# A change to a kernel

A Trainium2 kernel in Tile. Each change is traced through the code before it is run; then its result is given, and at the end why.

## The inputs

From the reference program:

~~~python
D_MODEL = 1024
BATCH = 1
SEQ = 1024
DEPTH = 2
GRID_W = 64
CTX_LEN = 256
EPS = 1e-6
POOL_WINDOWS = (2, 4, 8, 16)
POOL_GROUP = D_MODEL // 16
POOL_WIDTH = len(POOL_WINDOWS) * POOL_GROUP
DIFF_HEAD_DIM = 64
DIFF_V_DIM = 2 * DIFF_HEAD_DIM
DIFF_HEADS = (D_MODEL - POOL_WIDTH) // DIFF_V_DIM
DIFF_WIDTH = DIFF_HEADS * DIFF_V_DIM
QK_WIDTH = DIFF_HEADS * 2 * DIFF_HEAD_DIM
EVEN_IN_WIDTH = POOL_WIDTH + 2 * QK_WIDTH + DIFF_WIDTH
SPLIT_IDX = [POOL_WIDTH, POOL_WIDTH + QK_WIDTH, POOL_WIDTH + 2 * QK_WIDTH]
KV_START = POOL_WIDTH + QK_WIDTH
Q_BLOCK = 128
ROPE_THETA = 10000.0
ROPE_AXIS_PAIRS = DIFF_HEAD_DIM // 4
CHUNK = 128
SG_WIDTH = 2 * D_MODEL
SG_GROUPS = 8
SG_GROUP_DIM = SG_WIDTH // SG_GROUPS
FFN_HIDDEN = 4 * D_MODEL
kernel_name = 'hybrid_pool_diffattn_sgmlp_prefix_dit'
_first_inputs = setup_inputs
_narrow_inputs = setup_inputs
~~~

The reference program's inputs, by name, type and shape:

~~~text
x: float32 [1, 1024, 1024]
c: float32 [1, 1024]
ctx: float32 [1, 256, 1024]
c_ctx: float32 [1024]
ada_w: float32 [2, 1024, 6144]
ada_b: float32 [2, 6144]
norm_mix_g: float32 [2, 1024]
norm_ffn_g: float32 [2, 1024]
ffn_w1: float32 [2, 1024, 4096]
ffn_w2: float32 [2, 4096, 1024]
ev_w_in: float32 [1, 1024, 2560]
ev_w_out: float32 [1, 1024, 1024]
pool_w: float32 [1, 4, 64, 64]
pool_scale: float32 [1, 256]
q_norm_g: float32 [1, 64]
k_norm_g: float32 [1, 64]
lam_q1: float32 [1, 64]
lam_k1: float32 [1, 64]
lam_q2: float32 [1, 64]
lam_k2: float32 [1, 64]
sub_norm_g: float32 [1, 128]
od_w_in: float32 [1, 1024, 4096]
sg_ln_g: float32 [1, 2048]
sg_ln_b: float32 [1, 2048]
sg_w: float32 [1, 8, 128, 128]
sg_b: float32 [1, 8, 128]
od_w_out: float32 [1, 2048, 1024]
~~~

## The kernel

This version passes the check below. Parts that the changes do not touch are left out, as marked.

~~~python
from contextlib import ExitStack, contextmanager
import numpy as np
import concourse.bass as bass
import concourse.tile as tile
from concourse import mybir
from concourse.masks import make_identity
F32 = mybir.dt.float32
F32R = mybir.dt.float32r
AF = mybir.ActivationFunctionType
ALU = mybir.AluOpType
AX = mybir.AxisListType
PSUM = bass.MemoryType.PSUM
DRAM = bass.MemoryType.DRAM
P = 128
D = 1024
SEQ = 1024
CTX = 256
NK = SEQ + CTX
HEADS = 6
FF = 4096
EPS = 1e-6
LAM_INIT = 0.2
NT = SEQ // P
KT = D // P
POOL_WIDTH = 256
QK = 768
SGW = 2048
class Net:
    def __init__(self, tc, ins, out, stop=None, dumps=None):
        self.tc, self.nc, self.i, self.out = tc, tc.nc, ins, out
        self.stop, self.dumps = stop, dumps or {}
        self.n = 0
        self.pend = []
        self.w1_pre = []
        E = mybir.EngineType
        self.pin_engines = (E.PE, E.Activation, E.DVE, E.Pool)
        self.pe_pool = (E.PE, E.Pool)
        self.last_pin = {}
    def group(self, fn):
        fn()
        ready = []
        for p in self.pend:
            p[0] -= 1
            if p[0] <= 0:
                ready.append(p)
        self.pend = [p for p in self.pend if p[0] > 0]
        for p in ready:
            p[1]()
    def later(self, fn, delay=1):
        self.pend.append([delay, fn])
    def flush(self):
        while self.pend:
            self.group(lambda: None)
    def name(self, s):
        self.n += 1
        return f"{s}_{self.n}"
    def w_tile(self, shape):
        return self.wpool.tile(shape, F32R, tag="w", name=self.name("w"))
    def stage(self, shape):
        return self.spool.tile(shape, F32, tag="s", name=self.name("s"))
    def xt(self, shape, dt=F32):
        return self.xpool.tile(shape, dt, tag="x", name=self.name("x"))
    def ps(self, shape):
        return self.pspool.tile(shape, F32, tag="mm", bufs=self.n_mm, name=self.name("ps"))
    def tr(self, shape):
        return self.pspool.tile(shape, F32, tag="tr", bufs=self.n_tr, name=self.name("tr"))
    def small(self, shape, tag, bufs=4):
        return self.smalls.tile(shape, F32, tag=tag, bufs=bufs, name=self.name(tag))
    def split(self, hi, lo, src):
        nc = self.nc
        nc.scalar.copy(out=hi, in_=src)
        nc.vector.tensor_sub(lo, src, hi.bitcast(F32))
    def load_split(self, src, shape, scale=None, mk=None):
        nc = self.nc
        mk = mk or self.w_tile
        raw = self.stage(shape)
        nc.sync.dma_start(out=raw, in_=src)
        if scale is not None:
            nc.vector.tensor_mul(raw, raw, scale)
        hi, lo = mk(shape), mk(shape)
        self.split(hi, lo, raw)
        return hi, lo
    def mm3(self, ps, a, b, first, last, more=False):
        nc = self.nc
        (ah, al), (bh, bl) = a, b
        nc.tensor.matmul(ps, ah, bh, start=first, stop=False, skip_group_check=more)
        nc.tensor.matmul(ps, ah, bl, start=False, stop=False, skip_group_check=more)
        nc.tensor.matmul(ps, al, bh, start=False, stop=last, skip_group_check=more)
    def ada_row(self, l, part):
        return self.ad_d[l, 2 * part:2 * part + 2, :].rearrange("(o a) n -> o (a n)", o=1).broadcast_to([P, 1024])
    def row_tile(self, src=None):
        t = self.rpool.tile([P, 1024], F32, tag="row", name=self.name("row"))
        if src is not None:
            self.nc.scalar.dma_start(out=t, in_=src)
        return t
    def rows_mod(self, gain, l, sh, sc):
        a = self.row_tile(self.ada_row(l, sc))
        b = self.row_tile(self.ada_row(l, sh))
        g = self.stage([P, 1024])
        self.nc.scalar.dma_start(out=g, in_=gain.broadcast_to([P, 1024]))
        self.nc.vector.scalar_tensor_tensor(out=a, in0=a, scalar=1.0, in1=g, op0=ALU.add, op1=ALU.mult)
        return a, b
    def ada_gen(self, l, g, mk, ahead=False):
        nc = self.nc
        bias = self.stage([P, 512])
# ... lines 106 to 110 left out
        for k in range(KT):
            ts = []
            for hf in range(2):
                t = mk([P, 1024])
                c0 = g * 2048 + hf * 1024
                nc.sync.dma_start(out=t, in_=self.i["ada_w"][l, k * P:(k + 1) * P, c0:c0 + 1024])
# ... lines 117 to 129 left out
        if not ahead:
            yield
    def ada_all(self, items, mk):
        for l, g in items:
            yield from self.ada_gen(l, g, mk, True)
    def ada_tile(self, shape):
        return self.rpool.tile(shape, F32, tag="row", name=self.name("ad"))
    def rstd(self, ss, scale, n=1, tag="rstd"):
        nc = self.nc
        r = self.small([P, n], tag)
        nc.scalar.activation(r, ss, AF.Sqrt, bias=self.eps, scale=scale)
        nc.vector.reciprocal(out=r, in_=r)
        return r
    def norm_tile(self, X, t, a, b, H, delay=2):
# ... lines 144 to 152 left out
        nc.vector.scalar_tensor_tensor(out=h, in0=xt, scalar=r, in1=a, op0=ALU.mult, op1=ALU.mult)
        (nc.gpsimd if t < NT - 1 else nc.vector).tensor_add(h, h, b)
        def trans():
            for g in range(2):
                ps = self.tr([P, 4, P])
                for k in range(4):
                    nc.tensor.transpose(out=ps[:, k, :], in_=h[:, (g * 4 + k) * P:(g * 4 + k + 1) * P], identity=self.ident)
                dh = H[0][g][:, :, t0:t0 + P]
                dl = H[1][g][:, :, t0:t0 + P]
                nc.scalar.copy(out=dh, in_=ps)
                nc.vector.tensor_sub(dl, ps, dh.bitcast(F32))
        self.later(trans, delay)
    def build(self):
        tc, nc = self.tc, self.nc
        with ExitStack() as es:
            self.es = es
            E = es.enter_context
            pool = lambda name, bufs=1, **kw: E(tc.tile_pool(name=name, bufs=bufs, **kw))
            self.const = pool("const")
            self.mv = self.const.tile([P, NT, 2], F32, name="mv")
            self.lnr = self.const.tile([P, NT], F32, name="lnr")
# ... lines 174 to 179 left out
            self.qt_d = self.dram.tile([HEADS, 2, 2, 64, SEQ], F32, name="qt_d")
            self.kt_d = self.dram.tile([HEADS, 2, 2, 64, 2, NK], F32, name="kt_d")
            self.v_d = self.dram.tile([HEADS, P, NK], F32, name="v_d")
            self.ad_d = self.dram.tile([2, 12, 512], F32, name="ad_d")
            self.hid_d = self.dram.tile([FF // 256, P, 2, SEQ], F32, name="hid_d")
            self.x_d = self.dram.tile([NT, P, D], F32, name="x_d")
            self.vv_d = self.dram.tile([NT, 4, P, 512], F32, name="vv_d")
            with ExitStack() as e1:
                self.n_mm, self.n_tr = 4, 4
                self.pspool = e1.enter_context(tc.tile_pool(name="ps1", bufs=4, space=PSUM, reuse_waits="tile"))
# ... lines 190 to 200 left out
            self.pspool = E(tc.tile_pool(name="ps3", bufs=4, space=PSUM, reuse_waits="tile"))
            self.h0 = E(tc.tile_pool(name="h0", bufs=1, reuse_waits="tile"))
            H, X = self.phase3()
# ... lines 204 to 206 left out
            H, X = self.ffn(0, H, self.next_l1)
# ... lines 208 to 211 left out
            H, X = self.layer1(H)
# ... lines 213 to 216 left out
    def dump(self):
        nc = self.nc
        for nm, d in self.dumps.items():
            if nm in self.__dict__:
                s = self.__dict__[nm]
                if isinstance(s, list):
                    for i, t in enumerate(s):
                        nc.sync.dma_start(out=d[i], in_=t.bitcast(F32) if t.dtype == F32R else t)
                else:
                    nc.sync.dma_start(out=d, in_=s)
    def new_h(self, c):
        p = self.h0 if c == 0 else self.h1
        return tuple([p.tile([P, 4, 512], F32R, tag=nm, bufs=2, name=self.name(nm)) for _ in range(2)] for nm in ("hh", "hl"))
    @staticmethod
    def hk(H, c, k):
        return H[c][0][k // 4][:, k % 4, :], H[c][1][k // 4][:, k % 4, :]
    def phase01(self):
        tc, nc, I = self.tc, self.nc, self.i
        const = self.const
        self.ident = const.tile([P, P], F32, name="ident")
        make_identity(nc, self.ident)
        self.eps = const.tile([P, 1], F32, name="eps")
# ... lines 239 to 246 left out
        self.cstat = const.tile([P, KT, 32], F32, name="cstat")
        nc.gpsimd.memset(self.cstat, 0.0)
        nc.vector.tensor_copy(out=self.cstat[:, :, 0:2], in_=ps[:, 0:16].rearrange("p (a k) -> p k a", a=2))
        gcol = const.tile([P, KT], F32, name="gcol")
        nc.vector.tensor_copy(out=gcol, in_=ps[:, 16:24])
        with ExitStack() as es:
            hp = es.enter_context(tc.tile_pool(name="p1h", bufs=1))
            H = [(hp.tile([P, KT, 512], F32R, name=f"hh{c}"), hp.tile([P, KT, 512], F32R, name=f"hl{c}")) for c in range(2)]
            XT = {}
            def xhat(src, key, t, n):
                x = self.xt([P, D])
                nc.sync.dma_start(out=x, in_=src[t * P:(t + 1) * P, :])
                def go():
                    ss = self.small([P, 1], "ss")
                    sq = self.stage([P, D])
                    nc.scalar.activation(sq, x, AF.Square, accum_out=ss)
                    r = self.rstd(ss, 1.0 / D)
                    nc.vector.tensor_scalar_mul(x, x, r)
                    o = (t * P) % n
                    for g in range(2):
                        ps = self.tr([P, 4, P])
                        for k in range(4):
                            nc.tensor.transpose(out=ps[:, k, :], in_=x[:, (g * 4 + k) * P:(g * 4 + k + 1) * P], identity=self.ident)
                        for k2 in range(2):
                            kk = g * 2 + k2 if n == 512 else g
                            dst = XT[key][kk]
                            d = dst[:, :, o:o + P] if n == 512 else dst[:, 2 * k2:2 * k2 + 2, o:o + P]
                            if k2:
                                nc.scalar.copy(out=d, in_=ps[:, 2 * k2:2 * k2 + 2, :])
                            else:
                                nc.vector.tensor_copy(out=d, in_=ps[:, 2 * k2:2 * k2 + 2, :])
                return go
            for c in range(2):
                XT[c] = [self.wpool.tile([P, 2, 512], F32, tag="w", name=self.name("xT")) for _ in range(4)]
            XT[2] = [self.wpool.tile([P, 4, CTX], F32, tag="w", name=self.name("xTc")) for _ in range(2)]
            gos = [xhat(I["x"][0], t // 4, t, 512) for t in range(8)]
            with tc.tile_pool(name="ada0", bufs=4, reuse_waits="tile") as ap:
                for _ in self.ada_gen(0, 0, lambda s: ap.tile(s, F32, tag="ad", name=self.name("ad"))):
                    if gos:
                        gos.pop(0)()
            R = self.R0
            er = ExitStack()
            cp = er.enter_context(tc.tile_pool(name="p1c", bufs=1, reuse_waits="tile", side="right"))
            wx = er.enter_context(tc.tile_pool(name="p1w", bufs=5, reuse_waits="tile", side="right"))
            tp = es.enter_context(tc.tile_pool(name="p1t", bufs=2, reuse_waits="tile"))
            HC = (cp.tile([P, KT, CTX], F32R, name="hch"), cp.tile([P, KT, CTX], F32R, name="hcl"))
            w0 = self.head_weights(0, wx)
            gos = [xhat(I["ctx"][0], 2, t, CTX) for t in range(2)]
            ps = self.tr([P, 4, P])
            for i in range(4):
                nc.tensor.transpose(out=ps[:, i, :], in_=R[:, i * P:(i + 1) * P], identity=self.ident)
            pv = ps.rearrange("p i (j r) -> p j i r", r=32)
            A = const.tile([P, 2, KT], F32, name="acol")
            B = const.tile([P, 2, KT], F32, name="bcol")
            g2 = gcol.rearrange("p (j i) -> p j i", j=2)
            for off in range(2):
                nc.vector.scalar_tensor_tensor(out=A[:, off].rearrange("p (j i) -> p j i", j=2), in0=pv[:, 2:4, :, off], scalar=1.0,
                                               in1=g2, op0=ALU.add, op1=ALU.mult)
                nc.vector.tensor_copy(out=B[:, off].rearrange("p (j i) -> p j i", j=2), in_=pv[:, 0:2, :, off])
            def hchunk(key, dst, n, off):
                for k in range(KT):
                    src = XT[key][k // 2][:, k % 2, :] if n == 512 else XT[key][k // 4][:, k % 4, :]
                    nc.gpsimd.tensor_scalar(src, src, A[:, off, k:k + 1], B[:, off, k:k + 1], op0=ALU.mult, op1=ALU.add)
                    self.split(dst[0][:, k, :], dst[1][:, k, :], src)
            hchunk(0, H[0], 512, 0)
            hchunk(1, H[1], 512, 0)
            self.rope_tables()
            ad = self.ada_all(((0, 1), (0, 2)), self.ada_tile)
            for h in range(HEADS):
                if h == HEADS - 2:
                    self.pool_branch(H)
                wt = w0 if h == 0 else self.head_weights(h, None if h == HEADS - 1 else wx)
                lat, ctx = self.in_head(h, H, HC, tp, wt, ad if h > 0 else iter(()))
                if h < HEADS - 1:
                    lat(0)
                    if h == 0:
                        for g in gos:
                            g()
                        hchunk(2, HC, CTX, 1)
                        self.misc_consts()
                    lat(1)
                    ctx()
                else:
                    ctx()
                    er.close()
                    self.es_ha = ExitStack()
                    self.ha = self.es_ha.enter_context(tc.tile_pool(name="ha", bufs=1, reuse_waits="tile", side="right"))
                    self.hd = {}
                    for _ in self.head_load(0, self.ha, self.hd):
                        pass
                    lat(0)
                    lat(1)
            for _ in ad:
                pass
            self.flush()
    def misc_consts(self):
        nc, I, const = self.nc, self.i, self.const
        vrow = self.stage([P, P])[0:11]
        nc.scalar.dma_start(out=vrow[0:2], in_=I["pool_scale"].rearrange("o (k p) -> (o k) p", p=P))
        nc.scalar.dma_start(out=vrow[2:3], in_=I["sub_norm_g"])
        nc.scalar.dma_start(out=vrow[3:11], in_=I["sg_b"].rearrange("o k p -> (o k) p"))
        ps = self.tr([P, 11])
        nc.tensor.transpose(out=ps, in_=vrow, identity=self.ident[:11, :11])
        self.vcol = const.tile([P, 11], F32, name="vcol")
        nc.vector.tensor_copy(out=self.vcol, in_=ps)
        self.gsub = const.tile([P, 1], F32, name="gsub")
        nc.vector.tensor_scalar_mul(self.gsub, self.vcol[:, 2:3], 1.0 - LAM_INIT)
        lt = self.stage([P, 4, 64])
        for j, nm in enumerate(("lam_q1", "lam_q2", "lam_k1", "lam_k2")):
            nc.scalar.dma_start(out=lt[:, j, :], in_=I[nm].broadcast_to([P, 64]))
        nc.vector.tensor_mul(lt[:, 0:2, :], lt[:, 0:2, :], lt[:, 2:4, :])
        ls = const.tile([P, 2], F32, name="ls")
        nc.vector.tensor_reduce(ls, lt[:, 0:2, :], axis=AX.X, op=ALU.add)
        nc.scalar.activation(ls, ls, AF.Exp)
        self.nlam = const.tile([P, 1], F32, name="nlam")
        nc.vector.tensor_sub(self.nlam, ls[:, 1:2], ls[:, 0:1])
        nc.vector.tensor_scalar(self.nlam, self.nlam, -LAM_INIT, None, op0=ALU.add)
    def rope_tables(self):
        nc, I = self.nc, self.i
        gq = self.const.tile([P, 2, 64], F32, name="gq")
        nc.scalar.dma_start(out=gq[:, 0, :], in_=I["q_norm_g"].broadcast_to([P, 64]))
        nc.scalar.dma_start(out=gq[:, 1, :], in_=I["k_norm_g"].broadcast_to([P, 64]))
        self.gk = gq[:, 1, :]
        gs = self.xt([P, 2, 64])
        nc.vector.tensor_scalar_mul(gs[:, 0, :], gq[:, 0, :], 0.125)
        nc.vector.tensor_copy(out=gs[:, 1, :], in_=gq[:, 1, :])
        base = self.stage([P, 2, NT, 64])
        nc.sync.dma_start(out=base[:, 0], in_=I["rope_a"])
        nc.sync.dma_start(out=base[:, 1], in_=I["rope_b"])
        self.ra = self.xt([P, NT, 2, 64])
        self.rb = self.xt([P, NT, 2, 64])
        b2 = base.rearrange("p a t (i two) -> p a t i two", two=2)
        g2 = gs.rearrange("p s (i two) -> p s i two", two=2)
        rb = self.rb.rearrange("p t s (i two) -> p t s i two", two=2)
        for s in range(2):
            nc.vector.tensor_mul(self.ra[:, :, s, :], base[:, 0], gs[:, s, :].unsqueeze(1).broadcast_to([P, NT, 64]))
            for e in range(2):
                nc.vector.tensor_mul(rb[:, :, s, :, e], b2[:, 1, :, :, e],
                                     g2[:, s, :, 1 - e].unsqueeze(1).broadcast_to([P, NT, 32]))
    def qk_norm(self, ps, n, tp):
        nc = self.nc
        sq = tp.tile([P, n * 64], F32, tag="sq", bufs=1, name=self.name("sq"))
        nc.scalar.activation(sq, ps, AF.Square)
        ss = self.small([P, 4], "ssq")
        nc.vector.tensor_reduce(ss[:, :n], sq.rearrange("p (n d) -> p n d", d=64), axis=AX.X, op=ALU.add)
        r = self.rstd(ss[:, :n], 1.0 / 64, n=n, tag=f"rq{n}")
        qn = tp.tile([P, n, 64], F32, tag="qn", name=self.name("qn"))
        nc.vector.tensor_mul(qn, ps.rearrange("p (n d) -> p n d", d=64), r.unsqueeze(2).broadcast_to([P, n, 64]))
        return qn
    def head_weights(self, h, wx):
        nc = self.nc
        wt = []
        src = self.i["ev_w_in"][0][:, POOL_WIDTH:].rearrange("(k p) (s e) -> p k s e", p=P, s=3)
        sh = [P, 2, 3 * P]
        for kk in range(4):
            raw = self.stage([P, 2, 3, P])
            for k2 in range(2):
                nc.sync.dma_start(out=raw[:, k2], in_=src[:, 2 * kk + k2, :, h * P:(h + 1) * P])
            mk = lambda: wx.tile(sh, F32R, tag="wx", name=self.name("wx")) if wx else self.w_tile(sh)
            hi = mk() if kk == 0 else self.w_tile(sh)
            lo = mk()
            self.split(hi, lo, raw.rearrange("p k s e -> p k (s e)"))
            wt.append((hi, lo))
        return wt
    def in_head(self, h, H, HC, tp, wt, ad):
        nc = self.nc
        def tok(c, i, st):
            t = c * 4 + i
            ps = self.ps([P, 384])
            def main():
                for k in range(KT):
                    hi, lo = wt[k // 2]
                    self.mm3(ps, (H[c][0][:, k, i * P:(i + 1) * P], H[c][1][:, k, i * P:(i + 1) * P]),
                             (hi[:, k % 2, :], lo[:, k % 2, :]), k == 0, k == KT - 1)
            self.group(main)
            qn = self.qk_norm(ps[:, 0:256], 4, tp)
            nc.scalar.copy(out=st["vo"][:, i, :], in_=ps[:, 256:384])
            m1 = tp.tile([P, 2, 2, 64], F32, tag="m1", name=self.name("m1"))
            m2 = tp.tile([P, 2, 2, 64], F32, tag="m2", bufs=1, name=self.name("m2"))
            q4 = qn.rearrange("p (s c) d -> p s c d", s=2)
            nc.gpsimd.tensor_mul(m1, q4, self.ra[:, t].unsqueeze(2).broadcast_to([P, 2, 2, 64]))
            q5 = q4.rearrange("p s c (i two) -> p s c i two", two=2)
            m5 = m2.rearrange("p s c (i two) -> p s c i two", two=2)
            rb = self.rb[:, t].rearrange("p s (i two) -> p s i two", two=2)
            for e in range(2):
                nc.vector.tensor_mul(m5[:, :, :, :, e], q5[:, :, :, :, 1 - e],
                                     rb[:, :, :, e].unsqueeze(2).broadcast_to([P, 2, 2, 32]))
            nc.gpsimd.tensor_add(m1, m1, m2)
            mf = m1.rearrange("p s c d -> p (s c d)")
            def trans():
                if i == 0:
                    st["q"], st["k"] = self.tr([P, 4, P]), self.tr([P, 4, P])
                nc.tensor.transpose(out=st["q"][:, i, :], in_=mf[:, 0:P], identity=self.ident)
                nc.tensor.transpose(out=st["k"][:, i, :], in_=mf[:, P:2 * P], identity=self.ident)
                if i == 3:
                    c0 = c * 512
                    self.spill_q(h, c0, st["q"])
                    self.spill_k(h, CTX + c0, 512, st["k"])
                    nc.sync.dma_start(out=self.v_d[h, :, CTX + c0:CTX + c0 + 512], in_=st["vo"].rearrange("p i e -> p (i e)"))
            self.later(trans, 2)
            if i % 2:
                next(ad, None)
        def ctok(i, st):
            ps = self.ps([P, 256])
            def main():
                for k in range(KT):
                    hi, lo = wt[k // 2]
                    self.mm3(ps, (HC[0][:, k, i * P:(i + 1) * P], HC[1][:, k, i * P:(i + 1) * P]),
                             (hi[:, k % 2, P:], lo[:, k % 2, P:]), k == 0, k == KT - 1)
            self.group(main)
            kn = self.qk_norm(ps[:, 0:P], 2, tp)
            nc.scalar.copy(out=st["vo"][:, i, :], in_=ps[:, P:2 * P])
            nc.gpsimd.tensor_mul(kn, kn, self.gk.unsqueeze(1).broadcast_to([P, 2, 64]))
            def trans():
                if i == 0:
                    st["k"] = self.tr([P, 2, P])
                nc.tensor.transpose(out=st["k"][:, i, :], in_=kn.rearrange("p c d -> p (c d)"), identity=self.ident)
                if i == 1:
                    self.spill_k(h, 0, CTX, st["k"])
                    nc.sync.dma_start(out=self.v_d[h, :, 0:CTX], in_=st["vo"].rearrange("p i e -> p (i e)"))
            self.later(trans, 2)
            if i:
                next(ad, None)
        def lat(c):
            st = {"vo": tp.tile([P, 4, P], F32, tag="vo", name=self.name("vo"))}
            for i in range(4):
                tok(c, i, st)
        def ctx():
            st = {"vo": tp.tile([P, 2, P], F32, tag="vo", name=self.name("vo"))}
            for i in range(2):
                ctok(i, st)
        return lat, ctx
    def spill_q(self, h, c0, ps):
        o = self.xt([P, 2, 512], F32R)
        self.split(o[:, 0, :], o[:, 1, :], ps.rearrange("p i t -> p (i t)"))
        for c in range(2):
            dst = self.qt_d[h, c, :, :, c0:c0 + 512].rearrange("a p t -> p a t")
            self.nc.sync.dma_start(out=dst, in_=o[c * 64:c * 64 + 64].bitcast(F32))
    def spill_k(self, h, c0, n, ps):
        o = self.xt([P, 2, n], F32R)
        self.split(o[:, 0, :], o[:, 1, :], ps.rearrange("p i t -> p (i t)"))
        for c in range(2):
            for d in range(2):
                self.nc.sync.dma_start(out=self.kt_d[h, c, d, :, :, c0:c0 + n], in_=o[c * 64:c * 64 + 64].bitcast(F32))
    def pool_branch(self, H):
        nc, I = self.nc, self.i
        W = I["ev_w_in"][0]
        wt = [self.load_split(W[kk * 512:(kk + 1) * 512, 0:POOL_WIDTH].rearrange("(k p) e -> p k e", p=P), [P, 4, 256])
              for kk in range(2)]
        self.merged_raw = {}
        raw = self.stage([P, 2, P])
        nc.gpsimd.memset(raw, 0.0)
        for g in range(4):
            r = (g % 2) * 64
            nc.scalar.dma_start(out=raw[r:r + 64, g // 2, r:r + 64], in_=I["pool_w"][0, g])
        pw = self.w_tile([P, 2, P]), self.w_tile([P, 2, P])
        self.split(pw[0], pw[1], raw)
        PAD = 8
        L = SEQ + 2 * PAD
        mid = slice(PAD, PAD + SEQ)
        for ct in range(2):
            u, s1, s2 = self.xt([P, L]), self.xt([P, L]), self.xt([P, L])
            for tt in (u, s1, s2):
                nc.gpsimd.memset(tt[:, 0:PAD], 0.0)
                nc.gpsimd.memset(tt[:, PAD + SEQ:L], 0.0)
            for c in range(2):
                ps = self.ps([P, 512])
                def main():
                    for k in range(KT):
                        hi, lo = wt[k // 4]
                        self.mm3(ps, (hi[:, k % 4, ct * P:(ct + 1) * P], lo[:, k % 4, ct * P:(ct + 1) * P]),
                                 (H[c][0][:, k, :], H[c][1][:, k, :]), k == 0, k == KT - 1)
                self.group(main)
                nc.scalar.copy(out=u[:, PAD + c * 512:PAD + (c + 1) * 512], in_=ps)
            inv = self.stage([P, SEQ])
            nc.scalar.dma_start(out=inv, in_=I["pool_inv"][ct])
            def win(dst, src, left, right, a, b, p0=0):
                nc.vector.tensor_add(dst[p0:P, a:b], src[p0:P, a - left:b - left], src[p0:P, a + right:b + right])
            win(s1, u, 1, 0, 1, L)
            if ct == 0:
                win(s2, s1, 1, 1, PAD, PAD + SEQ, 64)
            else:
                win(s2, s1, 1, 1, 2, L - 1)
                win(s1, s2, 2, 2, 4, L - 3)
                win(s2, s1, 4, 4, PAD, PAD + SEQ, 64)
            for p0, src in ((0, s1), (64, s2)):
                q = slice(p0, p0 + 64)
                nc.vector.tensor_mul(inv[q], src[q, mid], inv[q])
            nc.vector.tensor_sub(u[:, mid], inv, u[:, mid])
            self.later(lambda ct=ct, u=u: self.pool_out(ct, u[:, mid], pw), 5)
    def pool_out(self, ct, pooled, pw):
        nc = self.nc
        y = self.xt([P, SEQ])
        self.merged_raw[ct] = y
        for c in range(2):
            s = slice(c * 512, (c + 1) * 512)
            pl = self.w_tile([P, 2, 512])
            self.split(pl[:, 0], pl[:, 1], pooled[:, s])
            ps = self.ps([P, 512])
            self.mm3(ps, (pw[0][:, ct, :], pw[1][:, ct, :]), (pl[:, 0], pl[:, 1]), True, True)
            nc.scalar.activation(y[:, s], ps, AF.Copy, scale=self.vcol[:, ct:ct + 1])
    def phase2(self):
        tc, nc = self.tc, self.nc
        with ExitStack() as es:
            op = lambda name, bufs=1, **kw: es.enter_context(tc.tile_pool(name=name, bufs=bufs, reuse_waits="tile", **kw))
            self.n_tr = 1
            self.pspool = op("ps2", 2, space=PSUM)
            self.sp = op("ps2s", 2, space=PSUM)
            self.ep = op("ep", 6)
            hb = op("hb", 1)
            self.tp = op("p2t", 2)
            ha = self.ha
            es.callback(self.es_ha.close)
            tc.keep_in_program_order(nc.scalar.preload_act_table_set("natural_log_exp_and_others"))
            with self.pinned():
                self.attention(ha, hb)
            hd = self.hd
            for h in range(HEADS):
                self.merged_raw[2 + h] = hd[h]["o"]
    @contextmanager
    def pinned(self, engines=None):
        engines = self.pin_engines if engines is None else engines
        traced = self.nc.cur_bb.bb.instructions
        n0 = len(traced)
        yield
        prev = self.last_pin
        for i in traced[n0:]:
# ... lines 574 to 576 left out
            if p is not None:
                self.tc.add_manual_dep(i, p.name, mybir.DependencyInfo(mybir.DependencyClass.NoSync, mybir.DependencyReason.DATA),
                                       reason="pinned")
            prev[i.engine] = i
    def attention(self, ha, hb):
        hd, n, lag = self.hd, HEADS * NT, 2
        tiles, pairs, self.tail = {}, {}, []
        for s in range(n + 7):
# ... lines 585 to 587 left out
            if cur:
                if t == 0 and h + 1 < HEADS:
                    loads = self.head_load(h + 1, hb if h % 2 == 0 else ha, hd)
                st = tiles[s] = {"h": hd[h], "t": t, "e": []}
                self.s_mm(st)
            if old:
                if q % 2 == 0:
                    pairs[q // 2] = {"h": hd[q // NT], "pr": (q % NT) // 2,
                                     "pt": [self.wpool.tile([P, 4, 256], F32, tag="w", name=self.name("pt")) for _ in range(3)]}
# ... lines 597 to 630 left out
    def head_load(self, h, hp, hd):
        nc = self.nc
        qs = hp.tile([P, 2, SEQ], F32R, tag="q", name=self.name("q"))
        ks = hp.tile([P, 2, 2, NK], F32R, tag="k", name=self.name("k"))
        v = hp.tile([P, NK], F32, tag="v", name=self.name("v"))
# ... lines 636 to 645 left out
    def s_mm(self, st):
        nc, hd, t, c = self.nc, st["h"], st["t"], len(st["e"])
        st["s"] = s = self.sp.tile([P, NK], F32, tag="s", name=self.name("sc"))
        for o0, n in ((0, 512), (512, 512), (1024, 256)):
            for a in range(2):
                nc.tensor.matmul(s[:, o0:o0 + n], hd["q"][:, c, t * P:(t + 1) * P], hd["k"][:, c, a, o0:o0 + n],
                                 start=(a == 0), stop=(a == 1))
        st["nm"] = self.small([P, 2], "nm")
    def s_max(self, st, i):
        s = (slice(0, 512), slice(512, NK))[i]
        self.nc.vector.tensor_reduce(st["nm"][:, i:i + 1], st["s"][:, s], axis=AX.X, op=ALU.max, negate=True)
    def s_exp(self, st, c):
        nc, hd, t, nm = self.nc, st["h"], st["t"], st["nm"]
        nc.vector.tensor_tensor(nm[:, 0:1], nm[:, 0:1], nm[:, 1:2], op=ALU.min)
        e = self.ep.tile([P, NK], F32, tag="e", name=self.name("e"))
        if c == 0:
            z = hd["z0"][:, t:t + 1]
        else:
            z = st["z1"] = self.small([P, 1], "z1")
        nc.scalar.activation(e, st["s"], AF.Exp, bias=nm[:, 0:1], accum_out=z)
        st["e"].append(e)
    def combine(self, st):
        nc = self.nc
        e0, e1 = st["e"]
        cc = self.small([P, 1], "cc")
        nc.vector.reciprocal(out=cc, in_=st["z1"])
        nc.vector.scalar_tensor_tensor(out=cc, in0=st["h"]["z0"][:, st["t"]:st["t"] + 1], scalar=self.nlam, in1=cc,
                                       op0=ALU.mult, op1=ALU.mult)
        nc.gpsimd.tensor_scalar(e1, e1, cc, 1.0, op0=ALU.mult, op1=ALU.mult)
        nc.gpsimd.tensor_add(e0, e0, e1)
    def wT(self, st, pair, g):
        nc = self.nc
        n = 4 if g < 2 else 2
        ps = self.tr([P, 4, P])
        for j in range(n):
# ... lines 681 to 684 left out
        if g < 2:
            nc.scalar.copy(out=dst, in_=ps[:, 0:n, :])
        else:
            nc.vector.tensor_copy(out=dst, in_=ps[:, 0:n, :])
    def pv(self, pair, k0, k1):
        nc = self.nc
        if k0 == 0:
            pair["ps"] = self.pspool.tile([P, 256], F32, tag="pv", bufs=1, name=self.name("pv"))
        for k in range(k0, k1):
            nc.tensor.matmul(pair["ps"], pair["h"]["v"][:, k * P:(k + 1) * P], pair["pt"][k // 4][:, k % 4, :],
                             start=(k == 0), stop=(k == NK // P - 1))
        if k1 == NK // P:
            pair["oT"] = self.tp.tile([P, 256], F32, tag="oT", name=self.name("oT"))
            nc.scalar.copy(out=pair["oT"], in_=pair["ps"])
    def pair_out(self, pair):
# ... lines 700 to 712 left out
        V, A = nc.vector, nc.scalar
        self.tail += [
            lambda: V.tensor_mul(zz, hd["z0"], hd["z0"]),
            lambda: V.tensor_scalar(zz, zz, EPS, 1.0, op0=ALU.mult, op1=ALU.mult),
            lambda: V.scalar_tensor_tensor(out=ms, in0=ms, scalar=1.0 / P, in1=zz, op0=ALU.mult, op1=ALU.add),
            lambda: A.activation(r, ms, AF.Ln),
            lambda: A.activation(r, r, AF.Exp, scale=-0.5),
            lambda: V.tensor_mul(ms, ms, r),
            lambda: V.tensor_mul(ms, ms, r),
            lambda: V.tensor_scalar(ms, ms, -0.5, 1.5, op0=ALU.mult, op1=ALU.add),
            lambda: V.tensor_mul(ms, ms, r),
        ]
        for i in range(4):
            w = slice(i * 2, i * 2 + 2)
            self.tail.append(lambda w=w: V.tensor_mul(o[:, w], o[:, w], ms[:, w].unsqueeze(2).broadcast_to([P, 2, P])))
    def tail_op(self):
        if self.tail:
            self.tail.pop(0)()
    def phase3(self):
        tc, nc, I = self.tc, self.nc, self.i
        H, X, M = [None, None], [], []
        g1b = self.row_tile(self.ada_row(0, 2))
        with tc.tile_pool(name="mgl", bufs=4, reuse_waits="tile") as ml, tc.tile_pool(name="mgh", bufs=12, reuse_waits="tile") as mh:
            for k in range(KT):
                hi, lo = ((mh if k < 6 else ml).tile([P, SEQ], F32R, tag="m", name=self.name("m")) for _ in range(2))
                for c in range(2):
                    s = slice(c * 512, (c + 1) * 512)
                    if k < 2:
                        self.split(hi[:, s], lo[:, s], self.merged_raw[k][:, s])
                        continue
                    ps = self.tr([P, 4, P])
                    for i in range(4):
                        nc.tensor.transpose(out=ps[:, i, :], in_=self.merged_raw[k][:, c * 4 + i, :], identity=self.ident)
                    ps = ps.rearrange("p i t -> p (i t)")
                    nc.scalar.activation(hi[:, s], ps, AF.Copy, scale=self.gsub)
                    nc.vector.scalar_tensor_tensor(out=lo[:, s], in0=ps, scalar=self.gsub, in1=hi[:, s].bitcast(F32),
                                                   op0=ALU.mult, op1=ALU.subtract)
                M.append((hi, lo))
            for t in range(NT):
                x = self.xt([P, D])
                nc.scalar.dma_start(out=x, in_=I["x"][0, t * P:(t + 1) * P, :])
                X.append(x)
            for n in range(2):
                s = slice(n * 512, (n + 1) * 512)
                wt = []
                for kk in range(4):
                    src = I["ev_w_out"][0, kk * 256:(kk + 1) * 256, s].rearrange("(k p) e -> p k e", p=P)
                    wt.append(self.load_split(src, [P, 2, 512], scale=g1b[:, s].unsqueeze(1).broadcast_to([P, 2, 512])))
                if n == 1:
                    a, b = self.rows_mod(I["norm_ffn_g"][0:1, :], 0, 3, 4)
                    H[0] = self.new_h(0)
                for t in range(NT):
                    ps = self.ps([P, 512])
                    def main():
                        for k in range(KT):
                            hi, lo = wt[k // 2]
                            self.mm3(ps, (M[k][0][:, t * P:(t + 1) * P], M[k][1][:, t * P:(t + 1) * P]),
                                     (hi[:, k % 2, :], lo[:, k % 2, :]), k == 0, k == KT - 1)
                    self.group(main)
                    nc.vector.tensor_add(X[t][:, s], X[t][:, s], ps)
# ... lines 773 to 776 left out
        self.h1 = self.es.enter_context(self.tc.tile_pool(name="h1", bufs=1, reuse_waits="tile"))
# ... lines 778 to 781 left out
        return H, X
    def out_accum(self, X, S, wt, t, ks):
        nc = self.nc
        for n in range(2):
            s = slice(n * 512, (n + 1) * 512)
            ps = self.ps([P, 512])
            def main():
                for k in range(ks):
                    self.mm3(ps, S(k), (wt[k][0][:, s], wt[k][1][:, s]), k == 0, k == ks - 1)
            self.group(main)
            nc.vector.tensor_add(X[t][:, s], X[t][:, s], ps)
    def sums(self, H):
        nc = self.nc
        f32 = lambda t, s=slice(None): t[:, s].bitcast(F32)
        T1, T2 = ([self.tp.tile([P, 4, 512], F32R, tag="T", name=self.name("T")) for _ in range(2)] for _ in range(2))
        T3, T4 = [], []
        self.T = (T1, T2, T3, T4)
        G, V = nc.gpsimd, nc.vector
        row = lambda: self.rpool.tile([P, 2, 512], F32, tag="row", name=self.name("T"))
        S = [slice(0, 2), slice(2, 4)]
        B = {}
        for ch in range(2):
            for g in range(2):
                B[ch, g] = row() if ch and g else self.xt([P, 2, 512])
                G.tensor_add(B[ch, g], f32(H[0][0][g], S[ch]), f32(H[0][1][g], S[ch]))
        yield
# ... lines 808 to 825 left out
    def half(self):
        return self.hp5.tile([P, 512], F32, tag="t5", name=self.name("t5"))
    def sq_relu(self, out, src):
        nc = self.nc
        r = self.half()
        nc.scalar.activation(r, src, AF.Relu)
        nc.vector.scalar_tensor_tensor(out=out, in0=src, scalar=0.0, in1=r, op0=ALU.max, op1=ALU.mult)
    def ffn1(self, l, H):
# ... lines 834 to 839 left out
        NP = FF // 256
        W = self.i["ffn_w1"][l]
# ... lines 842 to 844 left out
            def main():
                for k in range(KT):
                    self.mm3(ps, (w1[f][0][:, k, :], w1[f][1][:, k, :]), self.hk(H, c, k), k == 0, k == KT - 1)
# ... lines 848 to 858 left out
    def run_pairs(self, W, first, n, H, cls):
        state = {}
        if first not in self.pw:
            for _ in self.pair_prep(W, first):
                pass
        new = cls(self, first)
        new.load(0)
        new.load(1)
        for i in range(first, n + 1):
            nxt = self.pair_prep(W, i + 1) if i + 1 < n else iter(())
            with self.pinned(self.pin_engines[1:2] if i < n - 4 else ()):
                new = self.pair(i, i < n, i > first, H, state, nxt, new, cls if i + 1 < n else None)
    def pair_prep(self, W, i):
        nc = self.nc
        w = self.pw[i] = {}
        ra, rb = self.stage([P, 4, 256]), self.stage([P, 4, 256])
        for g, raw in enumerate((ra, rb)):
            nc.sync.dma_start(out=raw, in_=W[g * 512:(g + 1) * 512, i * 256:(i + 1) * 256].rearrange("(k p) f -> p k f", p=P))
        a11, a21, a12, a22 = ra[:, :, 0:P], ra[:, :, P:2 * P], rb[:, :, 0:P], rb[:, :, P:2 * P]
        def put(nm, src):
            t = self.w_tile([P, 2, 4, P])
            self.split(t[:, 0], t[:, 1], src)
            w[nm] = t
        G = nc.gpsimd
# ... lines 883 to 900 left out
    def product(self, ps, w, bk, first):
        def main():
            for k in range(4):
                self.mm3(ps, (w[:, 0, k, :], w[:, 1, k, :]), bk(k), first and k == 0, k == 3, not first)
        self.group(main)
    def pair(self, i, cur, old, H, state, nxt, n, cls):
        nc = self.nc
        V = nc.vector
        T1, T2, T3, T4 = self.T
        tk = lambda T: lambda k: (T[0][:, k, :], T[1][:, k, :])
        tx = lambda T: lambda k: (T[k // 2][0][:, k % 2, :], T[k // 2][1][:, k % 2, :])
        bk = lambda c, g: lambda k: self.hk(H, c, g * 4 + k)
        w = self.pw.get(i)
        o = state.pop("o", None)
        new = None
# ... lines 916 to 925 left out
        if cur:
            B = self.tr([P, 512])
# ... lines 928 to 964 left out
    def w2_tiles(self, c):
        hh = [x for g in zip(*self.new_h(c)) for x in g]
        halves = [x[:, g:g + 2] for x in hh for g in (0, 2)]
        return lambda shape: halves.pop(0).rearrange("p a n -> p (a n)")
    def ffn2(self, W, gate, hp, nxt, pre, ad):
        nc, I = self.nc, self.i
        NJ = W.shape[0] // 512
        X = []
# ... lines 973 to 979 left out
        NH = [None, None]
        def load_hid(c, g):
            raw = self.stage([P, 2, 512])
            nc.sync.dma_start(out=raw, in_=self.hid_d[j * 2 + g, :, :, c * 512:(c + 1) * 512])
            hi, lo = (hp.tile([P, 2, 512], F32R, tag="hid", name=self.name("hid")) for _ in range(2))
            self.split(hi, lo, raw)
            hid[c, g] = hi, lo
        for j in range(NJ):
            hid = {}
            w2 = []
            mk = None if j % 3 == 1 or j == NJ - 1 else self.w2_tiles(j % 3 // 2)
            for k in range(4):
                w2.append(self.load_split(W[j * 512 + k * P:j * 512 + (k + 1) * P, :], [P, D], scale=g2b, mk=mk))
                if k < 2 and j or k > 1 and not j:
                    load_hid(0, k % 2)
# ... lines 995 to 1003 left out
            for t in range(NT):
                c, o = t // 4, (t % 4) * P
                self.out_accum(X, lambda k: tuple(z[:, k % 2, o:o + P] for z in hid[c, k // 2]), w2, t, 4)
                if (t % 2 and 0 < j or t == 6 and j == NJ - 2) and not last:
                    next(ad, None)
                if not last:
                    continue
                if nxt:
                    if t % 4 == 0:
                        NH[c] = self.new_h(c)
                    norm = lambda t=t, c=c: self.norm_tile(X, t, a, b, NH[c], delay=min(4, 9 - t))
                    if t == NT - 1:
                        self.later(norm)
                    else:
                        norm()
                else:
                    nc.sync.dma_start(out=self.out[0, t * P:(t + 1) * P, :], in_=X[t])
        return NH, X
    def ffn(self, l, H, nxt):
        tc = self.tc
        self.pw = {}
        with ExitStack() as es:
            op = lambda name, bufs=1: es.enter_context(tc.tile_pool(name=name, bufs=bufs, reuse_waits="tile"))
            self.tp = op("tt", 4)
            self.hp5 = op("t5", 5)
            with self.pinned(self.pe_pool):
                self.ffn1(l, H)
        with tc.tile_pool(name="hid", bufs=8, reuse_waits="tile") as hp, self.pinned(self.pe_pool):
            ad = self.ada_all(((1, 0), (1, 1), (1, 2)), self.ada_tile) if l == 0 else ()
            return self.ffn2(self.i["ffn_w2"][l], self.ada_row(l, 5), hp, nxt, self.pre_v, ad)
    def w1_load(self, l, j, f):
        c0 = j * 512 + f * P
        return self.load_split(self.i["ffn_w1"][l, :, c0:c0 + P].rearrange("(k p) f -> p k f", p=P), [P, KT, P])
    def next_l1(self):
        return self.rows_mod(self.i["norm_mix_g"][1:2, :], 1, 0, 1)
    def pre_v(self):
        self.es_wx = ExitStack()
        wx = self.es_wx.enter_context(self.tc.tile_pool(name="wx", bufs=2, reuse_waits="tile", side="right"))
        W = self.i["od_w_in"][0]
        mk = lambda s: wx.tile(s, F32R, tag="wx", name=self.name("wx"))
        self.wv = [self.proj_weight(W, SGW, 0), self.proj_weight(W, SGW, 1, mk)]
    def pre_f1(self):
        self.w1_pre = [self.w1_load(1, 0, 0)]
    def next_f1(self):
        return self.rows_mod(self.i["norm_ffn_g"][1:2, :], 1, 3, 4)
    def proj_weight(self, W, c0, kk, mk=None):
        return self.load_split(W[kk * 256:(kk + 1) * 256, c0:c0 + 512].rearrange("(k p) e -> p k e", p=P), [P, 2, 512], mk=mk)
    def proj(self, H, wt, t):
        c, o = t // 4, (t % 4) * P
        ps = self.ps([P, 512])
        def main():
            for k in range(KT):
                hi, lo = wt[k // 2]
                hh, hl = self.hk(H, c, k)
                self.mm3(ps, (hh[:, o:o + P], hl[:, o:o + P]), (hi[:, k % 2, :], lo[:, k % 2, :]), k == 0, k == KT - 1)
        self.group(main)
        return ps
    def layer1(self, H):
        tc, nc, I = self.tc, self.nc, self.i
        W = I["od_w_in"][0]
        mv, rs = self.mv, self.lnr
        self.pw = {}
        with ExitStack() as es, self.pinned(self.pe_pool):
            op = lambda name, bufs=1: es.enter_context(tc.tile_pool(name=name, bufs=bufs, reuse_waits="tile"))
            self.hp5 = op("t5", 5)
            bs = op("l1v").tile([P, NT, 4, 6], F32, name="bs")
            es_t = ExitStack()
            for j in range(4):
                if j == 1:
                    self.es_wx.close()
                    self.tp = es_t.enter_context(tc.tile_pool(name="tt", bufs=4, reuse_waits="tile"))
                    ops = self.sums(H)
                wt = self.wv + [self.proj_weight(W, SGW + j * 512, kk) for kk in range(len(self.wv), 4)]
                self.wv = []
                if j == 3:
                    self.gate_consts()
                for t in range(NT):
                    ps = self.proj(H, wt, t)
                    v = self.half()
                    nc.scalar.activation(v, ps, AF.Gelu)
# ... lines 1084 to 1095 left out
    def gate_consts(self):
        nc, I = self.nc, self.i
        ct = self.h1.tile([P, 2048], F32, tag="hl", bufs=2, name="ct")
        self.sgT = ct[:, 0:1024].rearrange("p (g m) -> p g m", m=P)
        self.ones = ct[:, 1024:1152]
        self.diag = ct[:, 1152:1408].rearrange("p (i m) -> p i m", i=2)
        self.bt = ct[:, 1408:1920].rearrange("p (i q m) -> p i q m", i=2, q=2)
        self.gcols = ct[:, 1920:1952].rearrange("p (s f) -> p s f", s=2)
        self.ubuf = self.h1.tile([P, 2, 2, 512], F32, tag="hh", bufs=2, name="ubuf")
        nc.gpsimd.memset(self.ones, 1.0)
# ... lines 1106 to 1110 left out
        def trans():
            for h in range(2):
                ps = self.tr([P, 4, P])
                for g in range(4):
                    nc.tensor.transpose(out=ps[:, g, :], in_=raw[:, h * 4 + g, :], identity=self.ident)
                nc.scalar.copy(out=self.sgT[:, h * 4:h * 4 + 4, :], in_=ps)
            ps = self.tr([P, 32])
            nc.tensor.transpose(out=ps, in_=gb, identity=self.ident[:32, :32])
            nc.vector.tensor_copy(out=self.gcols.rearrange("p s f -> p (s f)"), in_=ps)
        self.later(trans, 4)
class FfnPair:
    def __init__(self, net, i):
        self.net, self.i = net, i
        self.hid = net.h1.tile([P, 2, SEQ], F32, tag=("hh", "hl")[i % 2], bufs=2, name=net.name("ho"))
    def mix(self, q, c):
        pass
    def load(self, c):
        pass
    def act(self, q, c, src, psum=False):
        net, nc = self.net, self.net.nc
        out = self.hid[:, q, c * 512:(c + 1) * 512]
        if psum:
            net.sq_relu(out, src)
        else:
            nc.vector.scalar_tensor_tensor(out=out, in0=src, scalar=0.0, in1=src, op0=ALU.max, op1=ALU.mult)
        if (q, c) == (0, 1):
            nc.sync.dma_start(out=net.hid_d[self.i], in_=self.hid)
class SgPair:
    def __init__(self, net, i):
        self.net, self.i, self.v = net, i, {}
        nc = net.nc
        d, bt = net.diag[:, i % 2], net.bt[:, i % 2]
        nc.gpsimd.tensor_scalar(d, net.ident, net.vcol[:, 3 + i:4 + i], 1.0, op0=ALU.mult, op1=ALU.mult)
        self.bt = bt
        self.d = d
    def load(self, c):
        net, nc, i = self.net, self.net.nc, self.i
        v = self.v[c] = net.rpool.tile([P, 4, 256], F32, tag="row", name=net.name("v"))
        nc.sync.dma_start(out=v, in_=net.vv_d[c * 4:c * 4 + 4, i // 2, :, (i % 2) * 256:(i % 2) * 256 + 256].rearrange("t p e -> p t e"))
        for b in range(4):
            t = c * 4 + b
            nc.scalar.activation(v[:, b], v[:, b], AF.Identity, scale=net.lnr[:, t:t + 1], bias=net.mv[:, t, 0:1])
    def bias(self):
        net, nc, i = self.net, self.net.nc, self.i
        ps = net.tr([P, 2, P])
        nc.tensor.matmul(ps[:, 0], net.ones, net.sgT[:, i, :], start=True, stop=True)
        nc.tensor.matmul(ps[:, 1], net.ones, self.d, start=True, stop=True)
        for q in range(2):
            f = 2 * i + q
            nc.vector.tensor_scalar(self.bt[:, q], ps[:, 0], net.gcols[:, 1, f:f + 1], 1.0, op0=ALU.mult, op1=ALU.mult)
            nc.vector.tensor_add(self.bt[:, q], self.bt[:, q], ps[:, 1])
    def mix(self, q, c):
        net, nc, i = self.net, self.net.nc, self.i
        if (q, c) == (0, 0):
            self.bias()
        f = 2 * i + q
        ps = net.tr([P, 4, P])
        for b in range(4):
            nc.tensor.matmul(ps[:, b], self.v[c][:, b, q * P:(q + 1) * P], net.sgT[:, i, :], start=True, stop=True)
        out = net.ubuf[:, q, c].rearrange("p (b m) -> p b m", m=P)
        nc.vector.scalar_tensor_tensor(out=out, in0=ps, scalar=net.gcols[:, 0, f:f + 1],
                                       in1=self.bt[:, q].unsqueeze(1).broadcast_to([P, 4, P]), op0=ALU.mult, op1=ALU.add)
    def act(self, q, c, src, psum=False):
        net, nc = self.net, self.net.nc
        out = net.ubuf[:, q, c]
        g = net.half() if psum else src
        nc.scalar.activation(g, src, AF.Gelu)
        nc.vector.tensor_mul(out, out, g)
        nc.sync.dma_start(out=net.hid_d[self.i, :, q, c * 512:(c + 1) * 512], in_=out)
def kernel_body(tc, ins, out, stop=None, dumps=None):
    Net(tc, ins, out, stop, dumps).build()
_INS = ['x', 'c', 'ctx', 'c_ctx', 'ada_w', 'ada_b', 'norm_mix_g', 'norm_ffn_g', 'ffn_w1', 'ffn_w2', 'ev_w_in', 'ev_w_out',
        'pool_w', 'pool_scale', 'q_norm_g', 'k_norm_g', 'lam_q1', 'lam_k1', 'lam_q2', 'lam_k2', 'sub_norm_g', 'od_w_in',
        'sg_ln_g', 'sg_ln_b', 'sg_w', 'sg_b', 'od_w_out']
def shape_tables():
# ... lines 1186 to 1190 left out
    b = np.stack([-sin, sin], axis=-1).reshape(SEQ, 64)
    tile_it = lambda m: np.ascontiguousarray(m.reshape(NT, P, 64).transpose(1, 0, 2)).astype(np.float32)
    pinv = np.zeros((2, P, SEQ), np.float32)
    for g, w in enumerate((2, 4, 8, 16)):
        lo, hi = np.clip(t - w // 2, 0, SEQ), np.clip(t + w // 2, 0, SEQ)
        pinv[g // 2, (g % 2) * 64:(g % 2) * 64 + 64] = (1.0 / (hi - lo)).astype(np.float32)
    return {"rope_a": tile_it(a), "rope_b": tile_it(b), "pool_inv": pinv}
def kernel(**inputs):
# ... lines 1199 to 1204 left out
    for name, a in host.items():
        arrays[f"in_{name}_dram"] = a
        aps[name] = nc.dram_tensor(f"in_{name}_dram", a.shape, mybir.dt.from_np(a.dtype), kind="ExternalInput").ap()
    out = nc.dram_tensor("out_0_dram", (1, SEQ, D), F32, kind="ExternalOutput").ap()
# ... lines 1209 to 1213 left out
~~~

## The check

Each version is built for the chip and then run in the instruction-level simulator with its race detector on. The run must end, and the outputs must be finite and agree with the reference within bounds. A version can fail by a data race, a semaphore race, a deadlock, NaN or inf, wrong values, a read of memory that it has not written, or a refusal by the build. The simulator fills memory that was never written with NaN and refuses most reads of bytes that still belong to an earlier tile. Tile gives a tile its slot at its first write; tiles of one tag take their slots in the order in which the code first writes them, while other ready work may be reordered; a deadlock over slots is found when the kernel is built.

## Change 1, to the kernel above

~~~diff
--- before.py
+++ after.py
@@ -312,10 +312,12 @@
             hchunk(1, H[1], 512, 0)
             self.rope_tables()
             ad = self.ada_all(((0, 1), (0, 2)), self.ada_tile)
+            wt = w0
             for h in range(HEADS):
                 if h == HEADS - 2:
                     self.pool_branch(H)
-                wt = w0 if h == 0 else self.head_weights(h, None if h == HEADS - 1 else wx)
+                if h == HEADS - 2:
+                    wt = self.head_weights(h, wx)
                 lat, ctx = self.in_head(h, H, HC, tp, wt, ad if h > 0 else iter(()))
                 if h < HEADS - 1:
                     lat(0)
@@ -324,8 +326,12 @@
                             g()
                         hchunk(2, HC, CTX, 1)
                         self.misc_consts()
+                    if h != HEADS - 3:
+                        wt = self.head_weights(h + 1, wx, kks=range(3))
                     lat(1)
                     ctx()
+                    if h != HEADS - 3:
+                        self.head_weights(h + 1, wx, wt, (3,))
                 else:
                     ctx()
                     er.close()
@@ -393,18 +399,17 @@
         qn = tp.tile([P, n, 64], F32, tag="qn", name=self.name("qn"))
         nc.vector.tensor_mul(qn, ps.rearrange("p (n d) -> p n d", d=64), r.unsqueeze(2).broadcast_to([P, n, 64]))
         return qn
-    def head_weights(self, h, wx):
-        nc = self.nc
-        wt = []
+    def head_weights(self, h, wx, wt=None, kks=range(4)):
+        nc = self.nc
+        wt = [] if wt is None else wt
+        in_wx = (range(5), (7,), range(4), (0, 7), range(5), ())[h]
         src = self.i["ev_w_in"][0][:, POOL_WIDTH:].rearrange("(k p) (s e) -> p k s e", p=P, s=3)
         sh = [P, 2, 3 * P]
-        for kk in range(4):
+        for kk in kks:
             raw = self.stage([P, 2, 3, P])
             for k2 in range(2):
                 nc.sync.dma_start(out=raw[:, k2], in_=src[:, 2 * kk + k2, :, h * P:(h + 1) * P])
-            mk = lambda: wx.tile(sh, F32R, tag="wx", name=self.name("wx")) if wx else self.w_tile(sh)
-            hi = mk() if kk == 0 else self.w_tile(sh)
-            lo = mk()
+            hi, lo = (wx.tile(sh, F32R, tag="wx", name=self.name("wx")) if i in in_wx else self.w_tile(sh) for i in (2 * kk, 2 * kk + 1))
             self.split(hi, lo, raw.rearrange("p k s e -> p k (s e)"))
             wt.append((hi, lo))
         return wt
@@ -533,7 +538,7 @@
                 q = slice(p0, p0 + 64)
                 nc.vector.tensor_mul(inv[q], src[q, mid], inv[q])
             nc.vector.tensor_sub(u[:, mid], inv, u[:, mid])
-            self.later(lambda ct=ct, u=u: self.pool_out(ct, u[:, mid], pw), 5)
+            self.later(lambda ct=ct, u=u: self.pool_out(ct, u[:, mid], pw), 5 - ct)
     def pool_out(self, ct, pooled, pw):
         nc = self.nc
         y = self.xt([P, SEQ])
~~~

### Trace

1. The diff, hunk by hunk.
- Head loop in `phase01`: `wt = w0` before the loop, and a full `head_weights(h, wx)` only at h = 4. For h = 0, 1, 2, 4 the next head's kk 0..2 come between `lat(0)` and `lat(1)`, and kk = 3 comes after `ctx()`. It touches tags "w" (4 KiB slots), "wx" (5 slots), and "s".
- `head_weights`: a table `in_wx` picks the pool of each of 8 tiles, and `wt` and `kks` are added. The tile shape stays `[P, 2, 384]`, 3072 bytes.
- `pool_branch`: the delay of `pool_out` goes from 5 to 5 - ct. This moves the ct = 1 output product, with its "w", "mm" and "x" tiles.

2. Which weights does each head multiply with? At h = 0, `wt` is w0, and `in_head(h, H, HC, tp, wt, ad...)` binds that list as its own parameter. `lat` and `ctx` close over that parameter, so rebinding `wt` in `phase01` before `lat(1)` does not reach them. The call `head_weights(h + 1, wx, wt, (3,))` appends to the new list.

3. Trips: h=0 builds head 1, h=1 builds head 2, and h=2 builds head 3. At h=3 the test `h != HEADS - 3` is false, so nothing is built and head 3's list is used. At h=4 `wt = self.head_weights(h, wx)` builds head 4 before `in_head`, then head 5 is built. At h=5 the else branch uses head 5's list. Every list has kk order 0,1,2 then 3, so `wt[k // 2]` finds four pairs before head h+1 is traced.

4. Does the Python yield the right tiles? `hi, lo = (... for i in (2 * kk, 2 * kk + 1))` gives exactly two values and is consumed at once, so `kk` is current. The table has six entries for h 0..5. Head 5's entry is empty, matching the former `None`. The default `wt=None` makes a new list each time. The source slice uses the passed `h`, which is h + 1 for a prefetch. No mismatch appears.

5. "wx", 5 slots. Counts per head are 5, 1, 4, 2, 5, 0.
- Head 1's only one, index 7, is first written after head 0's `ctx()`, whose matmuls are the last readers of head 0's five. A slot frees without waiting on anything later.
- Head 2's indices 0..3 are all written mid-head 1: 1 + 4 = 5 live, which just fits.
- Head 3's index 0 is written mid-head 2: 4 + 1 = 5. Its index 7 comes after head 2's `ctx()`.
- Head 4's five come at the start of h=4, with all of head 3's readers traced earlier.
No new "wx" tile needs a slot whose last reader is traced later.

6. "w" tiles. The slot count is on a left-out line, so only demand can be formed. Per head the counts are 3, 7, 4, 6, 3, 8. Which tiles still have readers after each prefetch?
- Mid-head 0: head 0's 3 plus head 1's 6 (indices 0..5) = 9. `XT[0]` and `XT[1]` were last read in `hchunk(0..1)`, and `XT[2]` in `hchunk(2, HC, CTX, 1)`, traced before the prefetch.
- Mid-head 1: 7 + 2 = 9.
- Mid-head 2: 4 + 5 = 9.
- Mid-head 4: 3 + 6 = 9, plus whatever the pool branch still holds.
Eight is already required by the passing code, since `phase3` keeps four hi/lo pairs across all t. Nine is therefore not proven to fit, but no printed line gives a smaller capacity. The initial `XT[0]`, `XT[1]` and w0 add to 11 in trace order, though w0 could be delayed, so that is no proof either.

7. What does the pool branch hold at the head 5 prefetch? It writes 4 weight tiles and 2 `pw` tiles. The 4 are last read by its own groups. `pw` is read in `pool_out`. For ct = 0, delay 5: the two ct = 1 groups bring it to 3, and tok 0, 1, 2 of head 4 bring it to 0. For ct = 1, delay 4: tok 0..3 give 3, 2, 1, 0, so it fires inside `self.group(main)` of the last tok of `lat(0)`. The prefetch is traced after that `lat(0)`, so `pw` and both `pl` tiles have no later readers. With the old delay it would have fired after tok 0 of `lat(1)`, behind six new "w" tiles. The changed delay closes that exposure, and the total stays at 9.

8. Is the earlier `pool_out(1)` complete in its operands? `u=u` and `ct=ct` are bound as defaults. The last write of `u` is `nc.vector.tensor_sub(u[:, mid], inv, u[:, mid])`, traced before `later`, and `vcol` was filled in `misc_consts` at h=0. All bytes are written before `self.split(pl[:, 0], pl[:, 1], pooled[:, s])`.

9. PSUM during that call: tag "mm" has 4 slots. Tok 3's `ps` is written but not yet evacuated, since `qk_norm` is traced after the group. `pool_out` takes two more, each drained by `nc.scalar.activation(y[:, s], ps, ...)`. That is at most 3 live, with room. Its accumulation starts with `first=True` in its own tile, and the Trainium skill's PSUM page confines that flag's clearing to the one bank written. Under tag "tr", `st["q"]` and `st["k"]` are unaffected.

10. Does "x" order change? Head 4's first spill is in the trans of tok 3, registered with delay 2, firing after tok 1 of `lat(1)`. Both the old and new places of `y` for ct = 1 precede it. Head 3's spills fire within the pool groups or tok 0/1, before either place. The order of "x" first writes is kept.

11. Tag "s": each prefetch takes three stages in the middle and one later; each is released by its split. Could a split wait on work behind it? Steps 5 and 6 found every needed slot freed by earlier-traced readers, provided nine "w" slots exist. `ada_gen` may hold its `bias` stage across a yield. Its remaining lines are left out, but full four-stage loads already fell between its yields in the old loop.

12. Closing of the right-side pools: `er.close()` comes at h=5 after `ctx()`. Head 4's wx tiles are last read in head 4's `ctx()`, and head 5 has none there. `HC` is last read by head 5's `ctx()`. Reuse by pool "ha" waits on those readers through Tile, so no old tile's bytes are overwritten before they are read.

13. Races and legality: the new writes are DMA into "s" and scalar/vector splits into SBUF, the same operand kinds as before, on tiles whose semaphores Tile generates. No pool grows, so space is unchanged. Arithmetic per head is identical.

14. Weighing: the riskiest access is the prefetch's hold of nine "w" tiles, worst at head 5. It is eased by `5 - ct`, and the table keeps every overlap at nine and "wx" at five. A count below nine would deadlock at build, but no printed line shows one. The forecast is a pass.

Verdict before the run: it passes the check (chance of passing: 79 in 100).

### Result

The version passed the check.

## Why change 1 passed

A near version deadlocked:

~~~text
DeadlockException: Deadlock detected!
Tile s_1472_6993 (needed by I-6994, InstDMACopy from kernel.py::77) is waiting for a slot of tag 's' of pool 'stg' (bufs=3); all of that tag's slots are held by s_1469_6986, s_574_3056, s_577_3063.
Tile w_576_3060 (needed by I-3062, InstTensorTensor from kernel.py::72) is waiting for a slot of tag 'w' of pool 'wts' (bufs=10); all of that tag's slots are held by w_502_2656, w_503_2657, w_526_2827, w_528_2833, w_529_2834, w_569_3045, w_570_3046, w_572_3052, w_573_3053, w_575_3059.
If the tiles on a line above must be live at the same time, raise bufs= for their tag or give some of them another tag.
  line 1211, in kernel: with tile.TileContext(nc) as tc:
~~~

From that version to this one (the hunks that bear on the fault; 2 others are left out):

~~~diff
--- before.py
+++ after.py
@@ -328,7 +328,9 @@
                         self.misc_consts()
                     if h != HEADS - 3:
-                        wt = self.head_weights(h + 1, wx, (1, 4, 2, 0, 0)[h])
+                        wt = self.head_weights(h + 1, wx, kks=range(3))
                     lat(1)
                     ctx()
+                    if h != HEADS - 3:
+                        self.head_weights(h + 1, wx, wt, (3,))
                 else:
                     ctx()
@@ -398,14 +400,15 @@
         nc.vector.tensor_mul(qn, ps.rearrange("p (n d) -> p n d", d=64), r.unsqueeze(2).broadcast_to([P, n, 64]))
         return qn
-    def head_weights(self, h, wx, nx):
-        nc = self.nc
-        wt = []
+    def head_weights(self, h, wx, wt=None, kks=range(4)):
+        nc = self.nc
+        wt = [] if wt is None else wt
+        in_wx = (range(5), (7,), range(4), (0, 7), range(5), ())[h]
         src = self.i["ev_w_in"][0][:, POOL_WIDTH:].rearrange("(k p) (s e) -> p k s e", p=P, s=3)
         sh = [P, 2, 3 * P]
-        for kk in range(4):
+        for kk in kks:
             raw = self.stage([P, 2, 3, P])
             for k2 in range(2):
                 nc.sync.dma_start(out=raw[:, k2], in_=src[:, 2 * kk + k2, :, h * P:(h + 1) * P])
-            hi, lo = (wx.tile(sh, F32R, tag="wx", name=self.name("wx")) if i < nx else self.w_tile(sh) for i in (2 * kk, 2 * kk + 1))
+            hi, lo = (wx.tile(sh, F32R, tag="wx", name=self.name("wx")) if i in in_wx else self.w_tile(sh) for i in (2 * kk, 2 * kk + 1))
             self.split(hi, lo, raw.rearrange("p k s e -> p k (s e)"))
             wt.append((hi, lo))
@@ -536,5 +539,5 @@
                 nc.vector.tensor_mul(inv[q], src[q, mid], inv[q])
             nc.vector.tensor_sub(u[:, mid], inv, u[:, mid])
-            self.later(lambda ct=ct, u=u: self.pool_out(ct, u[:, mid], pw), 5)
+            self.later(lambda ct=ct, u=u: self.pool_out(ct, u[:, mid], pw), 5 - ct)
     def pool_out(self, ct, pooled, pw):
         nc = self.nc
~~~

The tightest place is the head 5 prefetch at h = 4. It is traced between `lat(0)` and `lat(1)`, while head 4's weights still have readers in `lat(1)` and `ctx()`. The message gives tag "w" `bufs=10`.

The near version built all four kk there, with 0 "wx" tiles for head 5, and kept the `pool_out` delay at 5 for both ct. The names identify the ten holders:
- `w_502`, `w_503`: the `pw` pair, asked for consecutively.
- `w_526`, `w_528`, `w_529`: head 4's indices 5 to 7, with a stage name in the gap.
- `w_569` to `w_575`: head 5's first five.

`w_576` is head 5's sixth. The full demand was 2 + 3 + 8 = 13. `pw` waits for `pool_out(1)`, which fires in tok 0 of `lat(1)`, behind the prefetch, and whose own `pl` tiles take "w" slots only after head 5's. Head 4's three wait for later matmuls.

Two edits close this. `kks=range(3)` leaves 6 new tiles in the middle, and `(3,)` adds the last two after `ctx()`. `5 - ct` fires `pool_out(1)` in tok 3 of `lat(0)`, so `pw` is released first. The peak is 3 + 6 = 9. By count, either edit alone would need 11 (not run). A count above ten is not by itself a deadlock: the near version's prefetch at h = 1 asked for 7 + 4 = 11, and the message names no holder from there. What also matters is whether the work that frees the slots can run ahead of the waiting tile. The `in_wx` table keeps "wx" at 5 and the other heads' overlap at 9.

The rule comes from the message: tiles of one tag that are live together must fit its slots.

On a chip. No chip run of this version is shown, and a pass in the simulator leaves that open.

The trace in hindsight. Steps 6 and 7 decided it: nine "w" tiles at each prefetch, with `pw` released before head 5's. Recounted, both hold, as do step 5's "wx" sums.

One side remark is false. Step 10 says "Head 3's spills fire within the pool groups or tok 0/1". Its `lat(0)` spill fires at tok 1 of its own `lat(1)`, its `lat(1)` spill at `ctok(1)`, and its `ctx` spill in the second pool group. All still precede both places of `y`, so its conclusion stands.

Step 6 left open whether nine fit; the message's `bufs=10` settles that. Step 14's "A count below nine would deadlock at build" is too strong, as the near version's 11 against ten slots at h = 1 shows. Step 11 rested on left-out `ada_gen` lines, and the pass settles only that the build found no stage deadlock.

To carry over. When weight loads are moved ahead of the current head's last matmuls, count per tag the old tiles still to be read, the new ones, and tiles held by deferred callbacks such as `pool_out`. Count down each callback's delay group by group to see on which side of the load it fires.
